# A change to a kernel

A Trainium2 kernel in raw Bass. Each change is traced through the code before it is run; then its result is given, and at the end why.

## The inputs

From the reference program:

~~~python
D_MODEL = 2048
BATCH = 1
SEQ = 512
DEPTH = 2
DEC_BATCH = 8
DEC_SEQ = 4
PAST_LEN = 4096
PAGE_SIZE = 128
PLE_DIM = 256
CONV_W = 4
EPS = 1e-6
N_EVEN = (DEPTH + 1) // 2
N_ODD = DEPTH // 2
DN_HEADS = 8
DN_DK = 128
DN_DV = 128
DN_W = DN_HEADS * DN_DV
DN_QKV = 2 * DN_HEADS * DN_DK + DN_W
DN_CHUNK = 64
GLA_HEADS = 4
GLA_DK = 128
GLA_DV = 256
GLA_KW = GLA_HEADS * GLA_DK
GLA_W = GLA_HEADS * GLA_DV
GLA_RANK = 16
GLA_GATE_NORM = 16.0
GLA_CHUNK = 16
AB_SIZES = (DN_QKV, DN_HEADS, DN_HEADS, DN_W, GLA_KW, GLA_KW, GLA_W, GLA_RANK, GLA_W)
AB_IN = sum(AB_SIZES)
AB_OUT = DN_W + GLA_W
SSD_HEADS = 16
SSD_HEADDIM = 64
SSD_W = SSD_HEADS * SSD_HEADDIM
SSD_GROUPS = 4
SSD_STATE = 64
SSD_XBC = SSD_W + 2 * SSD_GROUPS * SSD_STATE
SSD_CHUNK = 64
LRU_W = 1024
LRU_BLOCKS = 16
LRU_BS = LRU_W // LRU_BLOCKS
LRU_C = 8.0
CD_SIZES = (SSD_W, SSD_XBC, SSD_HEADS, LRU_W, LRU_W)
CD_IN = sum(CD_SIZES)
CD_OUT = SSD_W + LRU_W
kernel_name = 'hybrid_deltanet_gla_ssd_rglru_step'
~~~

The reference program's inputs, by name, type and shape:

~~~text
x_prompt: float32 [1, 512, 2048]
x_sample: float32 [8, 4, 2048]
state_dn: float32 [1, 8, 8, 128, 128]
state_dn_conv: float32 [1, 8, 3, 3072]
state_gla: float32 [1, 8, 4, 128, 256]
state_ssd: float32 [1, 8, 16, 64, 64]
state_ssd_conv: float32 [1, 8, 3, 1536]
state_lru: float32 [1, 8, 1024]
state_lru_conv: float32 [1, 8, 3, 1024]
p_prompt: float32 [2, 1, 512, 256]
p_sample: float32 [2, 8, 4, 256]
norm_g: float32 [2, 2048]
final_norm: float32 [2048]
ab_w_in: float32 [1, 2048, 7200]
dn_conv_w: float32 [1, 4, 3072]
dn_a_log: float32 [1, 8]
dn_dt_bias: float32 [1, 8]
dn_norm: float32 [1, 128]
gla_wa2: float32 [1, 16, 512]
gla_ba: float32 [1, 512]
gla_norm: float32 [1, 256]
ab_w_out: float32 [1, 2048, 2048]
cd_w_in: float32 [1, 2048, 4624]
ssd_conv_w: float32 [1, 4, 1536]
ssd_conv_b: float32 [1, 1536]
ssd_a_log: float32 [1, 16]
ssd_dt_bias: float32 [1, 16]
ssd_d: float32 [1, 16]
ssd_norm: float32 [1, 1024]
lru_conv_w: float32 [1, 4, 1024]
lru_conv_b: float32 [1, 1024]
lru_wa: float32 [1, 16, 64, 64]
lru_ba: float32 [1, 1024]
lru_wx: float32 [1, 16, 64, 64]
lru_bx: float32 [1, 1024]
lru_lambda: float32 [1, 1024]
cd_w_out: float32 [1, 2048, 2048]
ple_w_proj: float32 [2, 256, 2048]
ple_norm: float32 [2, 2048]
ple_w_gate: float32 [2, 2048, 2048]
~~~

## The kernel

This version passes the check below. Parts that the changes do not touch are left out, as marked.

~~~python
from contextlib import ExitStack
import concourse.bass as bass
from concourse import mybir
F32, F32R, BF16, U16 = mybir.dt.float32, mybir.dt.float32r, mybir.dt.bfloat16, mybir.dt.uint16
ALU = mybir.AluOpType
ACT = mybir.ActivationFunctionType
P = 128
D_MODEL, SEQ, NB, LS = 2048, 512, 8, 4
NS = NB * LS
T = SEQ + NS
NT = SEQ // P
KT = D_MODEL // P
# ... lines 13 to 15 left out
GLA_H, GLA_KW, GLA_W, GLA_R = 4, 512, 1024, 16
SSD_H, SSD_W, SSD_G, SSD_N = 16, 1024, 4, 64
SSD_XBC = SSD_W + 2 * SSD_G * SSD_N
LRU_W = 1024
# ... lines 20 to 25 stand in the diff
AB_GQ = AB_Z + DN_W
AB_GK = AB_GQ + GLA_KW
AB_GV = AB_GK + GLA_KW
AB_LR = AB_GV + GLA_W
AB_GZ = AB_LR + GLA_R
CD_XBC = SSD_W
CD_DT = CD_XBC + SSD_XBC
CD_ZL = CD_DT + SSD_H
CD_XL = CD_ZL + LRU_W
def column_tiles():
    tiles = []
# ... lines 37 to 51 stand in the diff
    order = [(j, part) for j in range(n - 2) for part in "xz"] + [(j, part) for part in "xz" for j in (n - 2, n - 1)]
    tiles += [("cd", 0, ((CD_XL if part == "x" else CD_ZL) + P * j,), "cd", ("lru", j), part) for j, part in order]
    tiles += [("cdo", 0, (P * c,), "out1", None, None) for c in range(KT)]
    tiles += [("gate", 1, (P * c,), "gate1", None, None) for c in range(KT)]
    return tiles
# ... lines 57 to 64 left out
def gla_groups(h):
    return ([("lg", "gl_m", 1)] if h == 0 else []) + [("qk", "gl_at", 1)] + [(f"l{l}", "gl_at", l + 2) for l in range(7)] + \
           [("kt", "gl_kend", 1), ("v0", "gl_v", 1), ("v1", "gl_v", 2), ("ys", "y_smp", 1 + DN_H), ("sA", "gl_s", 1), ("o0", "gl_o1", 1),
            ("o1", "gl_o1", 2)] + ([("lgn", "gl_m", 2)] if h + 1 < GLA_H else []) + [("sb0", "gl_snew", 1), ("sb1", "gl_snew", 2), ("n", "gl_ln", 1)]
# ... lines 69 to 75 stand in the diff
PER_UNIT = {"dn_ln": 3, "dn_kb": 2, "dn_x": 6, "dn_tt": 6, "dn_u": 5, "dn_s": 4, "gl_at": 8, "gl_v": 2, "gl_o1": 2,
            "gl_snew": 2, "gl_um": 1, "gl_ed": 7, "gl_E": 7, "gl_qkt": 7, "gl_osq": 2, "sp_D": 2, "bc_b": 2,
            "bc_cb": 4, "tail_copied": 1, "nrm_ln": 1}
UNITS = [("ab_rows", 0)] + [("dn", h) for h in range(DN_H)] + [("gla", h) for h in range(GLA_H)] + [("ab_tail", 0)]
UNITS_CD = [("cd_rows", 0), ("bc", 0)] + [("ssd", p) for p in range(SSD_H // 2)] + \
           [("lru", j) for j in range(LRU_W // P)] + [("cd_tail", 0)]
def group_table():
# ... lines 83 to 85 left out
    def once(unit, name, reader):
        count[reader] = count.get(reader, 0) + 1
        add(unit, name, reader, count[reader])
    for t in range(NT + 1):
        if t == NT:
            once(("setup", 0), "pv", "in_copied")
        for i in range(2):
            once(("setup", 0), f"x{t}{i}", "in_copied")
    once(("norm", 0), "n", "nrm_ln")
    once(("setup", 0), "h0", "in_copied")
    once(("setup", 0), "h1", "in_copied")
# ... lines 97 to 102 stand in the diff
                add(unit, n, r, PER_UNIT.get(r, 1) * h + i)
        if kind == "gla":
            for n, r, i in gla_groups(h):
                add(unit, n, r, PER_UNIT.get(r, 1) * h + i)
        if kind == "ab_tail":
            for i in range(3):
                once(unit, f"t{i}", "tail_copied")
    for layer in range(2):
        if layer:
# ... lines 112 to 117 stand in the diff
                    add(unit, "bt", "bc_b", 1)
                    add(unit, "bts", "bc_b", 2)
                    for g in range(4):
                        add(unit, f"cb{g}", "bc_cb", g + 1)
                if kind == "ssd":
# ... lines 123 to 153 left out
PARAM_ROWS = {
# ... lines 155 to 158 left out
PARAM_DMAS = len(PARAM_ROWS) + 7
# ... lines 160 to 166 left out
def trunk(nc, I, O):
    with ExitStack() as ctx:
        def sb(name, shape, dt=F32):
            return ctx.enter_context(nc.sbuf_tensor(name, shape, dt))
        S = {n: ctx.enter_context(nc.semaphore("s_" + n)) for n in SEMS}
        psd = [ctx.enter_context(nc.psum_tensor(f"psd{i}", [P, 1024], F32)) for i in range(2)]
        psw = [ctx.enter_context(nc.psum_tensor(f"psw{i}", [P, 1024], F32)) for i in range(2)]
        xh, xl = sb("xh", [P, KT, T], F32R), sb("xl", [P, KT, T], F32R)
        arena = sb("arena", [P, KT * T])
        KH = KT // 2
# ... lines 177 to 182 stand in the diff
        rawsR = sb("rawsR", [P, 6 * T], F32R)
        with nc.sbuf_tensor("mix", [P, 5 * T], F32) as mix:
            pass
        mixR = sb("mixR", [P, 5 * T], F32R)
        stage = mix[:, 3 * T:5 * T].rearrange("p (e t) -> p e t", e=2)
        extra = sb("extra", [P, 4 * T])
        sbuf = sb("states", [P, 2048])
# ... lines 190 to 193 left out
        rowG, rowB, rowlr = (mix[:, T * i:T * i + T] for i in range(3))
        ident, ones = sb("ident", [P, P]), sb("ones", [P, P])
        cb16 = sb("cb16", [P, 14 * P + P + P + 32 + T + 8 * 32 + 8], BF16)
        c32 = sb("c32", [P, 6 * 32 + 2 + 4], BF16)
        masks = sb("masks", [P, CUT + NS], BF16)
        sel = sb("sel", [P, 2, 4, 32])
        cst = sb("cst", [P, 8])
        egt = sb("egt", [P, SSD_H * 12 + 8])
# ... lines 202 to 207 stand in the diff
        mine2, mine4 = c32[:, 6 * 32:6 * 32 + 2], c32[0:64, 6 * 32 + 2:6 * 32 + 6]
        MX = cb16[:, 0:7 * P].rearrange("p (l j) -> p l j", l=7)
        MT = cb16[:, 7 * P:14 * P].rearrange("p (l j) -> p l j", l=7)
        o16 = 14 * P
        ib16, negm, negs = cb16[:, o16:o16 + P], cb16[:, o16 + P:o16 + 2 * P], cb16[:, o16 + 2 * P:o16 + 2 * P + NS]
# ... lines 213 to 215 left out
        rowm = cb16[0:NS, o16 + T + NB * NS:o16 + T + NB * NS + NB]
# ... lines 217 to 251 left out
        def bc4(ap):
            return ap.unsqueeze(1).broadcast_to([ap.shape[0], NT, ap.shape[1]])
# ... lines 254 to 257 left out
        TILES = column_tiles()
# ... lines 259 to 264 left out
        ROWS = {t[3]: d for d, t in enumerate(TILES) if t[5] == "rows"}
        RAW = {}
# ... lines 267 to 269 left out
        DIRECT = {d: i for u in (("dn", 0), ("bc", 0)) for i, d in enumerate(RAW[u, "x"])}
# ... lines 271 to 274 left out
        def raw_tile(u, part="x", i=0):
            at = DIRECT[RAW[u, part][i]]
# ... lines 277 to 281 left out
        for units in (UNITS, UNITS_CD):
            tiles = [d for u in units for part in "xvz" for d in RAW.get((u, part), []) if d not in DIRECT]
# ... lines 284 to 393 left out
        def y_out(t):
            if t == 2:
                return sbuf[:, :]
            return (raws, extra, None, w_raw[:, :].rearrange("p r k n -> p (r k n)"))[t][:, 0:D_MODEL]
        def token_rstd(t, n):
# ... lines 399 to 404 stand in the diff
        @block.sync
        def _(sp):
            def load_x(t):
                _, n = tok(t)
                src = I["x_prompt"][0, P * t:P * t + P] if t < NT else I["x_sample"].rearrange("b s d -> (b s) d")
                for dst, c0, c1 in x_parts(t):
                    sp.dma_start(dst[0:n, 0:P * (c1 - c0)], src[:, P * c0:P * c1]).then_inc(S[f"xy_loaded{t}"], 16)
            for t in range(3):
                load_x(t)
            for q in range(NQ * len(TILES)):
                if q == 2:
                    load_x(3)
                    load_x(4)
# ... lines 418 to 424 stand in the diff
                                 src.rearrange("(k p) n -> p k n", p=P)).then_inc(S[f"w_landed{q % NW}"], 16)
            for t in (0, 2):
                for half in range(2):
                    sp.wait_ge(S["out_dve"], 2 * (t // 2) + half + 1)
                    cs = slice(1024 * half, 1024 * half + 1024)
# ... lines 430 to 436 left out
        landed, count = [], [0] * NW
        for q in range(NQ * len(TILES)):
            count[q % NW] += 16 * len(TILES[q // NQ][2])
            landed.append(count[q % NW])
# ... lines 441 to 446 stand in the diff
                r = q % NW
                ph = phases.index(TILES[d][3])
                if k == 0 and d >= 2:
                    pe.wait_ge(S[f"dense_read{d % 2}"], d // 2)
                if d == first[TILES[d][3]]:
                    pe.wait_ge(S["x_ready"], KT * ph + k + 1)
# ... lines 453 to 458 stand in the diff
                                       x[:, k, HALF * half:HALF * (half + 1)],
                                       start=(k == 0 and i == 0), stop=(k == KT - 1 and i == 2))
                mm.then_inc(S["slice_done"], 1)
            def fill(to):
# ... lines 463 to 465 left out
            def group(u, name):
                if (u, name) in target:
                    fill(target[u, name])
                g = NO[u, name]
                if g >= 2:
                    _, _, reader, value = GROUPS[g - 2]
                    pe.wait_ge(S[reader], value)
                return psw[g % 2]
            def all_tokens(W, lhsT, rhs, **kw):
                pe.matmul(W[:, SEQ - CUT:SEQ], lhsT, rhs[:, 0:CUT], **kw)
                return pe.matmul(W[:, SEQ:SEQ + T - CUT], lhsT, rhs[:, CUT:T], **kw)
# ... lines 477 to 491 left out
            def small_blocks(W, lhsT, rhs, samples):
                for t, j in TILES32:
                    rows, c = slice(32 * j, 32 * j + 32), slice(32 * t, 32 * t + 32)
# ... lines 495 to 534 left out
            def norm(i):
                W = group(("norm", i), "n")
                pe.wait_ge(S["sq_added"], i + 1)
                if i == 0:
                    pe.matmul(W[:, SEQ - CUT:SEQ], ones[:, :], rstd[:, 0:CUT], start=True, stop=True)
                    pe.matmul(W[:, SEQ:SEQ + CUT], ones[:, :], rstd[:, CUT:SEQ], start=True, stop=True)
                    pe.matmul(W[:, SEQ + CUT:SEQ + CUT + NS], ones[0:NS, :], rstd[0:NS, SEQ:T], start=True,
# ... lines 542 to 547 stand in the diff
                st = slot(4)
                for t in range(NT):
                    pe.transpose(W[:, P * t:P * t + P], st[:, P * t:P * t + P], ident[:, :])
                four_times(W[:, SEQ:SEQ + P], st[:, SEQ:T], ident[:, :]).then_inc(S["work_ready"], 1)
            def one_row(h, beta=0):
                return onehot[:, beta, h:h + 1].broadcast_to([P, P]), rowR[:, :]
            def decay_exponents(u, name, h):
                W = group(u, name)
                sel, rows = one_row(h)
# ... lines 557 to 560 left out
            def dn(h):
# ... lines 562 to 571 left out
                all_tokens(W, ones[:, :], slot(6), start=True, stop=True).then_inc(S["work_ready"], 1)
                W = group(u, "ssk")
                all_tokens(W, ones[:, :], slot(7), start=True, stop=True).then_inc(S["work_ready"], 1)
                W = group(u, "gbc")
                pe.wait_ge(S["rows_split"], 1)
                all_tokens(W, *one_row(h), start=True, stop=True).then_inc(S["work_ready"], 1)
                W = group(u, "bbc")
                all_tokens(W, *one_row(h, 1), start=True, stop=True).then_inc(S["work_ready"], 1)
# ... lines 580 to 688 left out
            def gla(h):
# ... lines 690 to 694 left out
                SS = extra[:, 0:1024].rearrange("p (t e) -> p t e", t=NT)
# ... lines 696 to 740 left out
            def bc():
# ... lines 742 to 760 left out
            def ssd(p):
# ... lines 762 to 871 left out
            pe.wait_ge(S["consts_loaded"], 16)
            pe.wait_ge(S["dve_chain"], 1)
            for t in range(NT + 1):
                _, n = tok(t)
                if t == NT:
                    W = group(u, "pv")
                    pe.wait_ge(S["params_loaded"], 16 * len(PARAM_ROWS))
# ... lines 879 to 894 left out
            pe.wait_ge(S["params_loaded"], PARAM_DMAS * 16)
# ... lines 896 to 901 left out
            for i in range(8):
                mm = pe.transpose(W[:, 512 + 32 * i:512 + 32 * i + 32], sbuf[0:32, 1024 + P * i:1024 + P * i + P],
                                  ident[0:32, 0:32])
            mm.then_inc(S["work_ready"], 1)
# ... lines 906 to 911 stand in the diff
                elif u[0] == "gla":
                    gla(u[1])
# ... lines 914 to 918 left out
            gate(0)
            fill(first_slice("cd") + SL - 1)
# ... lines 921 to 926 stand in the diff
                              stop=True).then_inc(S["work_ready"], 1)
                    columns_of_rows(u)
                elif u[0] == "bc":
                    bc()
# ... lines 931 to 943 left out
        def _(act):
            at, chained, stores, split, loaded = [0], [0], [0], [0, 0], [0, 0]
            def link(ins):
                chained[0] += 1
                ins.then_inc(S["act_chain"], 1)
                act.wait_ge(S["act_chain"], chained[0])
            def split_hi(q):
# ... lines 951 to 956 stand in the diff
                if d in staged:
                    i, e, n = staged[d]
                    act.wait_ge(S[f"dense_read{d % 2}"], d // 2 + 1)
# ... lines 960 to 970 left out
            def group(u, name):
                skip(u, name)
                g = NO[u, name]
                act.wait_ge(S["work_ready"], g + 1)
                return psw[g % 2]
# ... lines 976 to 982 left out
            def rstd_of(W, out, ready, value, done, ln):
                act.activation(out, W[:, WT], ACT.Ln, bias=cst[:, 0:1], scale=ready).then_inc(ln, 1)
                act.wait_ge(ln, value)
                act.activation(out, out, ACT.Exp, scale=-0.5).then_inc(done, 1)
            def square(i, c, before=None):
                if i % 2:
                    d = first[f"out{i // 2}"] + c
                    act.wait_ge(S[f"dense_read{d % 2}"], d // 2 + 1)
# ... lines 991 to 996 left out
                dst = sbuf[:, T:2 * T] if c == 0 else extra[:, T * (2 + c % 2):T * (3 + c % 2)]
                act.activation(dst, hT(c), ACT.Square).then_inc(S["nrm_sq"], 1)
# ... lines 999 to 1001 left out
            def hi_part(ph, c, y=None):
                if ph:
                    act.wait_ge(S["slice_done"], first_slice(phases[ph]) - SL + c + 1)
                src = norm_scale(ph)
                if src is None:
                    act.copy(xh[:, c, :], y).then_inc(S["x_hi"], 1)
                else:
                    act.mul(xh[:, c, :], hT(c), src[:, c:c + 1]).then_inc(S["x_hi"], 1)
            def last_tile(ph, square_of):
# ... lines 1011 to 1013 left out
                    hi_part(ph, c)
                fill(base + SL)
# ... lines 1016 to 1027 stand in the diff
                rows_tail(DN_H, 1, small[H, 0:1], small[H, 1:2], slot(5), SL * (d + 1) + 2)
            def rows_tail(nh, n, bias, alog, a, base):
                H = slice(0, nh)
# ... lines 1031 to 1038 left out
            def columns_of_rows(u):
                W = group(u, "c0")
                act.copy(cols[:, :, :], W[:, 0:SEQ + P].rearrange("p (t c) -> p t c", t=NT + 1)).then_inc(S["rows_copied"], 1)
            def decays(W, dst, col, done):
# ... lines 1043 to 1045 left out
                act.activation(dst[0:NS, SEQ:T], W[0:NS, SEQ:T], ACT.Exp, bias=cols[0:NS, NT, col:col + 1]).then_inc(done, 1)
# ... lines 1047 to 1049 left out
                act.wait_ge(S["dn_silu"], h + 1)
                act.activation(slot(6, 2), slot(0, 2), ACT.Square).then_inc(S["dn_sq"], 1)
            def dn(h):
# ... lines 1053 to 1059 stand in the diff
                if h:
                    act.wait_ge(S["dn_y"], h)
                act.activation(slot(3), W[:, WT], ACT.Ln, bias=cst[:, 0:1]).then_inc(S["dn_ln"], 1)
                W = group(u, "ssk")
                act.activation(slot(4), W[:, WT], ACT.Ln, bias=cst[:, 0:1]).then_inc(S["dn_ln"], 1)
# ... lines 1065 to 1070 left out
                act.activation(slot(5), W[:, WT], ACT.Exp).then_inc(S["dn_eg"], 1)
# ... lines 1072 to 1078 left out
                def u_copy(t):
                    W = group(u, f"u{t}")
                    act.copy(uu[:, P * t:P * t + P], W[:, 0:P]).then_inc(S["dn_u"], 1)
                u_copy(0)
                W = group(u, "ys")
                act.copy(extra[:, 1664:2176], W[:, 0:512]).then_inc(S["y_smp"], 1)
                W = group(u, "us")
                act.copy(uu[:, SEQ:SEQ + P], W[:, 0:P]).then_inc(S["dn_u"], 1)
# ... lines 1087 to 1100 left out
            def gate_logs(u, name, h):
                W = group(u, name)
                act.activation(slot(5), W[:, WT], ACT.Abs, bias=pvc("gla_ba", h)).then_inc(S["gl_abs"], 1)
# ... lines 1104 to 1114 left out
            def gla(h):
# ... lines 1116 to 1133 left out
                act.copy(kend, W[:, 0:SEQ + P]).then_inc(S["gl_kend"], 1)
                for e in range(2):
                    W = group(u, f"v{e}")
                    ec = slice(P * e, P * e + P)
                    act.copy(vt[:, :, ec], W[:, 0:SEQ + P].rearrange("p (t c) -> p t c", t=NT + 1)).then_inc(S["gl_v"], 1)
                W = group(u, "ys")
                act.copy(extra[:, 1536:2048], W[:, 0:512]).then_inc(S["y_smp"], 1)
# ... lines 1141 to 1156 left out
            def bc():
# ... lines 1158 to 1164 left out
                act.copy(Bt[:, 0:NT, :], W[:, :].rearrange("p (t n) -> p t n", t=NT)).then_inc(S["bc_b"], 1)
                W = group(u, "bts")
                act.copy(Bt[:, NT, :], W[:, 0:256]).then_inc(S["bc_b"], 1)
                act.wait_ge(S["bc_conv"], 2)
                act.activation(slot(2, 2), slot(2, 2), ACT.Silu).then_inc(S["bc_silu"], 1)
                for g in range(SSD_G):
                    W = group(u, f"cb{g}")
                    act.copy(slot(4 + g)[:, 0:SEQ], W[:, 0:SEQ])
                    act.copy(slot(4 + g)[0:NS, SEQ:T], W[0:NS, SEQ:T]).then_inc(S["bc_cb"], 1)
            def ssd(p):
                u = ("ssd", p)
                if p == 0:
                    fill(target[u, "start"])
# ... lines 1178 to 1184 stand in the diff
                    decays(W, slot(i), 2 * p + i, S["sp_D"])
                W = group(u, "ebc")
                act.activation(arena[:, 6176:6176 + T], W[:, WT], ACT.Exp).then_inc(S["sp_ebc"], 1)
# ... lines 1188 to 1192 left out
                act.copy(extra[:, 512:768], W[:, 0:256]).then_inc(S["y_smp"], 1)
# ... lines 1194 to 1204 left out
            def lru(j):
# ... lines 1206 to 1211 left out
                act.activation(lru_slot(j, 1), W[:, WT], ACT.Sigmoid, bias=pvc("lru_ba", j)).then_inc(S["lr_r"], 1)
                W = group(u, "i")
                act.activation(lru_slot(j, 2), W[:, WT], ACT.Sigmoid, bias=pvc("lru_bx", j)).then_inc(S["lr_i"], 1)
# ... lines 1215 to 1226 left out
                    act.activation(raw_tile(("lru", n), "z"), raw_tile(("lru", n), "z"), ACT.Silu).then_inc(S["cd_z"], 1)
# ... lines 1228 to 1236 left out
            def tail(u, first_group):
                for n in range(3):
                    rows = 36 if (u[0], n) == ("cd_tail", 2) else 27
# ... lines 1240 to 1344 left out
            for t in range(NT + 1):
# ... lines 1346 to 1348 left out
                if t == NT:
# ... lines 1350 to 1352 left out
                    act.copy(pv[:, 2 * P:2 * P + 124], W[:, 2 * P:2 * P + 124]).then_inc(S["in_copied"], 1)
                for i in range(2):
                    W = group(u, f"x{t}{i}")
                    dst = arena[:, :].rearrange("p (c t) -> p c t", c=KT)[:, 8 * i:8 * i + 8, c0:c0 + n]
                    act.copy(dst, W[:, :].rearrange("p (c t) -> p c t", c=8)[:, :, 0:n]).then_inc(S["in_copied"], 1)
# ... lines 1358 to 1372 left out
            act.copy(hist[:, 0:24, 0:24], W[:, 0:768].rearrange("p (i r) -> p i r", i=24)[:, :, 0:24]).then_inc(S["in_copied"], 1)
            W = group(u, "h1")
            act.copy(hist[:, 24:36, 0:24], W[:, 0:288].rearrange("p (i r) -> p i r", i=12))
            act.copy(hist[:, 36:44, 0:32], W[:, 512:768].rearrange("p (i r) -> p i r", i=8)).then_inc(S["in_copied"], 1)
# ... lines 1377 to 1393 left out
            fill(first_slice("cd") + SL)
            norm(2)
            for u in UNITS_CD:
                if u[0] == "cd_rows":
# ... lines 1398 to 1404 stand in the diff
                    act.activation(small[H, 20:28], rowG[H, SEQ:T].rearrange("p (b i) -> p b i", b=NB)[:, :, LS - 1],
                                   ACT.Exp).then_inc(S["eg_rows"], 1)
                    W = group(u, "eg")
                    act.copy(egt[:, 0:SSD_H * 12], W[:, 0:SSD_H * 12]).then_inc(S["rows_copied"], 1)
# ... lines 1409 to 1425 left out
        def _(dve):
            at, chained, evac, split, used = [0], [0], [0], [0, 0], set()
            def go(ins):
                chained[0] += 1
                ins.then_inc(S["dve_chain"], 1)
            def wait_chain():
                dve.wait_ge(S["dve_chain"], chained[0])
            def link(ins):
                go(ins)
# ... lines 1435 to 1448 stand in the diff
                    if u in CD:
                        m = CD.index(u)
# ... lines 1451 to 1453 left out
                if d in staged:
                    _, e, n = staged[d]
                    dst = stage[:, e, :]
                    if n > 16:
                        dve.wait_ge(S[f"stage_stored{e}"], n - 16)
                if d in (first["ab"], first["cd"]):
                    dve.wait_ge(S["nrm_rstd"], 1 if d == first["ab"] else 3)
                dve.tensor_tensor(dst, psd[d % 2][:, D0:D0 + T], rstd[:, :], ALU.mult)\
                   .then_inc(S[f"dense_read{d % 2}"], 1)
# ... lines 1463 to 1472 left out
            def group(u, name):
                skip(u, name)
                g = NO[u, name]
                dve.wait_ge(S["work_ready"], g + 1)
                return psw[g % 2]
# ... lines 1478 to 1484 left out
            def lo_part(ph, c, y=None):
                dve.wait_ge(S["x_hi"], KT * ph + c + 1)
                src = norm_scale(ph)
                if src is None:
                    dve.tensor_tensor(xl[:, c, :], y, xh[:, c, :].bitcast(F32), ALU.subtract).then_inc(S["x_ready"], 1)
# ... lines 1490 to 1549 left out
            def by_token(dst, W, col, width=P, nh=1, done=None):
# ... lines 1551 to 1553 left out
                ins = dve.tensor_tensor(view(dst, NT + 1), view(W[:, 0:SEQ + P], NT + 1),
# ... lines 1555 to 1576 left out
            def to_chunk_end(rows, dst, G, done):
                for a, b, n, m in ((0, SEQ, NT, P), (SEQ, T, NB, LS)):
                    g = G[0:rows, a:b].rearrange("p (t i) -> p t i", t=n)
                    ins = dve.tensor_tensor(dst[0:rows, a:b].rearrange("p (t i) -> p t i", t=n),
# ... lines 1581 to 1585 left out
            def rows_g(nh, n, bias, a, base):
                H = slice(0, nh)
# ... lines 1588 to 1600 left out
            def rows_ab():
# ... lines 1602 to 1608 left out
                direct_tile(("dn", 0), 0, lambda i, w: pvc("dn_conv_w", 24 * w + 8 * i), None, S["dn_conv"])
                H = slice(0, DN_H)
# ... lines 1611 to 1623 left out
            def rows_cd():
# ... lines 1625 to 1628 left out
                H = slice(0, SSD_H)
# ... lines 1630 to 1639 left out
                eg = slot(11)[H, 0:SSD_H * 12].rearrange("p (h c) -> p h c", h=SSD_H)
# ... lines 1641 to 1646 left out
            def dn(h):
# ... lines 1648 to 1766 left out
            def gla(h):
# ... lines 1768 to 1773 left out
                SS = extra[:, 0:1024].rearrange("p (t e) -> p t e", t=NT)
# ... lines 1775 to 1834 left out
                for t in range(1, NT):
                    ins = dve.scalar_tensor_tensor(SS[:, t, :], SS[:, t - 1, :], eG[:, P * t + P - 1:P * t + P],
# ... lines 1837 to 1852 left out
                for i in range(2):
# ... lines 1854 to 1856 left out
                    half = sbuf[:, 1024 * i:1024 * i + 1024]
# ... lines 1858 to 1867 left out
            def bc():
# ... lines 1869 to 1873 left out
                for pair in (0, 1):
                    tiles = (2 * pair, 2 * pair + 1)
# ... lines 1876 to 1884 left out
            def ssd(p):
# ... lines 1886 to 1916 left out
                for e in range(2):
                    go(dve.tensor_tensor(slot(e)[:, 0:SEQ], slot(e)[:, 0:SEQ], slot(4 + g)[:, 0:SEQ], ALU.mult))
                    ins = dve.tensor_tensor(slot(e)[0:NS, SEQ:T], slot(e)[0:NS, SEQ:T], slot(4 + g)[0:NS, SEQ:T], ALU.mult)
# ... lines 1920 to 1925 left out
                eg = egt[hp, 24 * p:24 * p + 24].rearrange("p (h c) -> p h c", h=2)
                for t in range(NT):
# ... lines 1928 to 1930 left out
                    ins = dve.tensor_tensor(SS[hp, P * t + P:P * t + 2 * P], SS[hp, P * t + P:P * t + 2 * P],
# ... lines 1932 to 1953 left out
                if e2:
# ... lines 1955 to 1959 left out
                    for e in range(2):
                        ye = extra[:, 1024 + T * e:1024 + T * (e + 1)]
                        ins = dve.scalar_tensor_tensor(ye, ye, pvc("ssd_norm", p - 1 + e), raws[:, 5 * T:6 * T], ALU.mult,
# ... lines 1963 to 2010 left out
                    dve.tensor_tensor(lru_slot(n, 1), lru_slot(n, 6), raw_tile(("lru", n), "z"), ALU.mult).then_inc(S["lr_y"], 1)
# ... lines 2012 to 2026 left out
            def out_proj(layer):
                for c in range(KT):
# ... lines 2029 to 2033 left out
                    dve.wait_ge(S["slice_done"], tile_end(d))
                    if c % 4 == 0:
                        dve.wait_ge(S[f"h_loaded{c // 4}"], 16 * (layer + 1))
                    dve.tensor_tensor(hT(c), hT(c), psd[d % 2][:, D0:D0 + T], ALU.add)\
                       .then_inc(S[f"dense_read{d % 2}"], 1)
# ... lines 2039 to 2044 left out
            def gate(layer):
                u = ("gate", layer)
                for c in range(KT):
# ... lines 2048 to 2052 left out
                    dve.wait_ge(S["slice_done"], SL * (d + 1))
# ... lines 2054 to 2060 left out
                    dve.tensor_tensor(e, psd[d % 2][:, D0:D0 + T], rstd[:, :], ALU.mult)\
                       .then_inc(S[f"dense_read{d % 2}"], 1)
# ... lines 2063 to 2071 left out
                    dve.tensor_tensor(e, e, W[:, WT], ALU.mult).then_inc(S["gate_read"], 1)
# ... lines 2073 to 2077 left out
                        dve.wait_ge(S["gate_done"], KT + c + 1)
                        dve.tensor_scalar(e, hT(c), pvc("final_norm", c), None, ALU.mult).then_inc(S["y_done"], 1)
# ... lines 2080 to 2085 stand in the diff
            go(dve.memset(rowR[:, :].bitcast(F32), 0.0))
            go(dve.memset(onehot[:, :, :].bitcast(F32), 0.0))
            wait_chain()
            dve.wait_ge(S["consts_loaded"], 16)
            for base in range(0, P, 32):
                go(dve.tensor_copy(onehot[base:base + SSD_H, base // 64, :], ident[base:base + SSD_H, base:base + SSD_H]))
            dve.wait_ge(S["pool_chain"], 1)
# ... lines 2093 to 2117 left out
            lam = pvc("lru_lambda", 0, 8)
            link(dve.tensor_scalar(small[:, 56:64], lam, -1.0, 0.0, ALU.mult, ALU.max))
# ... lines 2120 to 2145 stand in the diff
                    gla(u[1])
                else:
# ... lines 2148 to 2167 left out
        def _(pool):
            chained, reads = [0], [0]
            def link(ins):
                chained[0] += 1
                ins.then_inc(S["pool_chain"], 1)
                pool.wait_ge(S["pool_chain"], chained[0])
            def load_raws(u, part="x"):
                tiles = RAW[u, part]
                n, at = len(tiles), sum(len(RAW.get((u, p), [])) for p in "xvz"["xvz".index(part)::-1][1:])
# ... lines 2177 to 2183 left out
            def sample_rows(u, n, tile, src=0):
# ... lines 2185 to 2187 left out
                for i in range(n):
# ... lines 2189 to 2193 left out
                    ins = pool.tensor_copy(smp[:, i, :, TAPS - 1:], x[:, SEQ:T].rearrange("p (b s) -> p b s", b=NB))
                    if i == n - 1 or u[0] == "bc" and i == 1:
                        ins.then_inc(S["smp_ready"], 1)
# ... lines 2197 to 2201 left out
                        tails(x, tile(i), 1 if u[0] in ("bc", "ssd") and i == n - 1 else 0)
            def tails(x, tile, last):
                link(pool.tensor_copy(hist[:, tile, 0:3], x[:, SEQ - 3:SEQ]))
                ins = pool.tensor_copy(hist[:, tile, 3:27].rearrange("p (b r) -> p b r", b=NB),
                                       x[:, SEQ:T].rearrange("p (b s) -> p b s", b=NB)[:, :, 1:])
                if last:
                    reads[0] += 1
                    ins.then_inc(S["x_read"], 1)
                    pool.wait_ge(S["x_read"], reads[0])
                else:
# ... lines 2212 to 2217 stand in the diff
            pool.wait_ge(S["in_copied"], X_COPIED)
            arena3 = arena[:, :].rearrange("p (c t) -> p c t", c=KT)
# ... lines 2220 to 2226 left out
            for dst, c0 in ((raws[0:24, 3 * T:3 * T + 1536], 0), (sbuf[0:24, 0:1024], 1536), (extra[0:24, SSD_XBC:SSD_XBC + 512], 2560)):
                pool.dma_start(dst, dnc[:, c0:c0 + dst.shape[1]]).then_inc(S["params_loaded"], 16)
            pool.dma_start(extra[0:24, 0:SSD_XBC], I["state_ssd_conv"][0].rearrange("b r c -> (b r) c"))\
                .then_inc(S["params_loaded"], 16)
            pool.dma_start(sbuf[0:24, 1024:2048], I["state_lru_conv"][0].rearrange("b r c -> (b r) c"))\
                .then_inc(S["params_loaded"], 16)
            pool.dma_start(sbuf[24:32, 1024:2048], I["state_lru"][0]).then_inc(S["params_loaded"], 16)
            pool.dma_start(cb16[:, :], I["cb"]).then_inc(S["params_loaded"], 16)
# ... lines 2235 to 2238 left out
            for e in range(2):
                pool.dma_start(egt[64 * e:64 * e + 64, SSD_H * 12:SSD_H * 12 + 8],
# ... lines 2241 to 2246 stand in the diff
                if c > 1:
                    pool.wait_ge(S["sq_summed"], (KT - 2) * (i - 1) + c - 1)
# ... lines 2249 to 2280 left out
            def dn(h):
# ... lines 2282 to 2306 left out
            def gla(h):
# ... lines 2308 to 2330 left out
            def ssd(p):
# ... lines 2332 to 2339 left out
                for base in (0, 32):
                    ins = pool.tensor_copy(selp[base:base + SSD_H, :].rearrange("p (h e) -> p h e", h=2),
# ... lines 2342 to 2363 left out
                for i in range(2):
                    eg = egt[hp, 12 * (2 * p + i) + 4:12 * (2 * p + i) + 12].unsqueeze(2).broadcast_to([SSD_N, NB, SSD_N])
                    ins = pool.tensor_tensor(Sn[:, :, i, :], Sin[:, :, i, :], eg, ALU.mult)
# ... lines 2367 to 2424 left out
            for u in UNITS_CD:
# ... lines 2426 to 2435 left out
                elif u[0] == "cd_tail":
# ... lines 2437 to 2442 left out
                    l0 = 2048
# ... lines 2444 to 2470 left out
def _constants():
# ... lines 2472 to 2480 left out
    negm = np.where(j < i, -1e30, 0.0)
    s = np.arange(NS)
    negs = np.zeros((P, NS))
# ... lines 2484 to 2488 left out
    rowm = np.zeros((P, NB))
# ... lines 2490 to 2509 left out
~~~

## The check

Each version is built for the chip and then run in the instruction-level simulator with its race detector on. The run must end, and the outputs must be finite and agree with the reference within bounds. A version can fail by a data race, a semaphore race, a deadlock, NaN or inf, wrong values, a read of memory that it has not written, or a refusal by the build. The simulator fills memory that was never written with NaN and refuses most reads of bytes that still belong to an earlier tile.

## Change 1, to the kernel above

~~~diff
--- before.py
+++ after.py
@@ -20,6 +20,7 @@
 TAPS = 4
 HALF = T // 2
 D0 = SEQ - HALF
+ROW_COLS = 32
 CUT = SEQ // 2
 WT = slice(SEQ - CUT, SEQ - CUT + T)
 AB_BETA, AB_A, AB_Z = DN_QKV, DN_QKV + DN_H, DN_QKV + 2 * DN_H
@@ -37,15 +38,15 @@
     for h in range(DN_H):
         tiles += [("ab", 0, (c + P * h,), "ab", ("dn", h), part)
                   for c, part in ((0, "x"), (DN_W, "x"), (2 * DN_W, "x"), (AB_Z, "z"))]
-    tiles.insert(1, ("ab", 0, (AB_BETA, AB_A, AB_LR, AB_LR), "ab", None, "rows"))
+    tiles.insert(1, ("ab", 0, (AB_BETA, AB_LR), "ab", None, "rows"))
     for h in range(GLA_H):
         tiles += [("ab", 0, (c,), "ab", ("gla", h), part)
                   for c, part in ((AB_GQ + P * h, "x"), (AB_GK + P * h, "x"), (AB_GV + 2 * P * h, "v"),
                                   (AB_GV + 2 * P * h + P, "v"), (AB_GZ + 2 * P * h, "z"), (AB_GZ + 2 * P * h + P, "z"))]
     tiles += [("abo", 0, (P * c,), "out0", None, None) for c in range(KT)]
     tiles += [("gate", 0, (P * c,), "gate0", None, None) for c in range(KT)]
-    tiles += [("cd", 0, (CD_DT,), "cd", None, "rows")]
-    tiles += [("cd", 0, (CD_XBC + SSD_W + P * c,), "cd", ("bc", 0), "x") for c in range(4)]
+    bc = [("cd", 0, (CD_XBC + SSD_W + P * c,), "cd", ("bc", 0), "x") for c in range(4)]
+    tiles += bc[:1] + [("cd", 0, (CD_DT,), "cd", None, "rows")] + bc[1:]
     for p in range(SSD_H // 2):
         tiles += [("cd", 0, (c + P * p,), "cd", ("ssd", p), part) for c, part in ((CD_XBC, "x"), (0, "z"))]
     n = LRU_W // P
@@ -69,7 +70,7 @@
 def ssd_groups(p):
     return [("dmA", "sp_D", 1), ("dmB", "sp_D", 2), ("ebc", "sp_ebc", 1), ("xt", "sp_v", 1), ("sP", "sp_s", 1),
             ("ss", "sp_snew", 1), ("ys", "y_smp", 1 + DN_H + GLA_H), ("i", "sp_i", 1), ("o", "sp_o", 1)] + ([("n", "sp_ln", 1)] if p % 2 else [])
-FILL = {("cd_rows", "eg"): 5.0, (("dn", 0), "ssq"): 11.0, ("bc", "bt"): 4.0, ("dn", "ssq"): 8.0, ("dn", "o"): 3.0, ("dn", "dm"): 1.8, ("dn", "kk"): 2.0, ("dn", "x1"): 1.5, ("dn", "x3"): 1.3, ("dn", "x5"): 1.6, ("gla", "l0"): 2.0, ("gla", "o0"): 2.0, ("gla", "o1"): 1.5, ("gla", "qk"): 2.0, ("ssd", "i"): 1.5, ("ssd", "sP"): 1.5, ("ssd", "n"): 1.3, ("lru", "i"): 1.1}
+FILL = {("ab_rows", "rq"): 0.15, ("cd_rows", "rq"): 0.5, ("cd_rows", "eg"): 5.0, (("dn", 0), "ssq"): 11.0, ("bc", "bt"): 4.0, ("dn", "ssq"): 8.0, ("dn", "o"): 3.0, ("dn", "dm"): 1.8, ("dn", "kk"): 2.0, ("dn", "x1"): 1.5, ("dn", "x3"): 1.3, ("dn", "x5"): 1.6, ("gla", "l0"): 2.0, ("gla", "o0"): 2.0, ("gla", "o1"): 1.5, ("gla", "qk"): 2.0, ("ssd", "i"): 1.5, ("ssd", "sP"): 1.5, ("ssd", "n"): 1.3, ("lru", "i"): 1.1}
 LEAD = {"dn": lambda h: 36 - 2 * max(0, h - 1), "gla": lambda h: (34, 28, 24, 20)[h], "bc": lambda _: 4,
         "ssd": lambda p: 30 - 2 * p, "lru": lambda j: (16, 14, 13, 12, 11, 10, 10, 10)[j]}
 EARLY = (14, 8)
@@ -97,6 +98,7 @@
     for unit in UNITS:
         kind, h = unit
         if kind == "ab_rows":
+            once(unit, "rq", "rows_copied")
             once(unit, "c0", "rows_copied")
         if kind == "dn":
             for n, r, i in dn_groups():
@@ -112,6 +114,7 @@
             for unit in UNITS_CD:
                 kind, h = unit
                 if kind == "cd_rows":
+                    once(unit, "rq", "rows_copied")
                     once(unit, "eg", "rows_copied")
                     once(unit, "c0", "rows_copied")
                 if kind == "bc":
@@ -177,6 +180,8 @@
         QH, NW = KT // 4, 6
         NQ = KT // QH
         w_raw = sb("w_raw", [P, NW, QH, P])
+        with nc.sbuf_tensor("w_full", [P, NW, QH, P], F32) as w_full:
+            pass
         w_hi, w_lo = sb("w_hi", [P, NW, QH, P], F32R), sb("w_lo", [P, NW, QH, P], F32R)
         with nc.sbuf_tensor("raws", [P, 6 * T], F32) as raws:
             pass
@@ -202,6 +207,7 @@
         small = sb("small", [P, 64])
         selp = sb("selp", [P, P], F32R)
         rowR, onehot = sb("rowR", [P, T], F32R), sb("onehot", [P, 2, SSD_H], F32R)
+        gather = sb("gather", [P, P])
         rstd = sb("rstd", [P, T])
         wa2 = sb("wa2", [P, GLA_KW])
         C32 = c32[:, 0:6 * 32].rearrange("p (l j) -> p l j", l=6)
@@ -399,6 +405,8 @@
             return small[0:n, 44 + t:45 + t] if t < NT else small[0:n, 43:44]
         def y_tokens(t):
             return arena[:, :].rearrange("p (c t) -> p c t", c=KT)[:, :, P * t:P * t + P]
+        def used_columns(q):
+            return ROW_COLS if TILES[q // NQ][5] == "rows" else P
         block = ctx.enter_context(nc.Block())
         W_DRAM = {"ab": I["ab_w_in"], "abo": I["ab_w_out"], "gate": I["ple_w_gate"], "cd": I["cd_w_in"],
                   "cdo": I["cd_w_out"]}
@@ -418,7 +426,7 @@
                 name, layer, starts, *_ = TILES[q // NQ]
                 if q >= NW:
                     sp.wait_ge(S["lo_ready"], q - NW + 1)
-                width = P // len(starts)
+                width = used_columns(q) // len(starts)
                 for i, c in enumerate(starts):
                     src = W_DRAM[name][layer, P * QH * (q % NQ):P * QH * (q % NQ + 1), c:c + width]
                     sp.dma_start(w_raw[:, q % NW, :, width * i:width * (i + 1)],
@@ -441,6 +449,14 @@
         @block.tensor
         def _(pe):
             at = [0]
+            def rows_slice(out, k, r):
+                quarter, s = k // QH, k % QH
+                x, half = (xh, xl)[s // 2], slice(HALF * (s % 2), HALF * (s % 2 + 1))
+                for j in range(QH):
+                    mm = pe.matmul(out[32 * j:32 * j + 32, D0 + half.start:D0 + half.stop], w_full[:, r, j, 0:ROW_COLS],
+                                   x[:, QH * quarter + j, half].bitcast(F32),
+                                   start=(quarter == 0 and s < 2), stop=(quarter == NQ - 1 and s >= 2))
+                mm.then_inc(S["slice_done"], 1)
             def dense_slice(n):
                 d, k = ORDER[n]
                 q = NQ * d + k // QH
@@ -453,6 +469,9 @@
                 if k % QH == 0:
                     pe.wait_ge(S["lo_ready"], q + 1)
                 out = psd[d % 2]
+                if TILES[d][5] == "rows":
+                    rows_slice(out, k, r)
+                    return
                 for i, (w, x) in enumerate(((w_hi, xh), (w_hi, xl), (w_lo, xh))):
                     for half in range(2):
                         mm = pe.matmul(out[:, D0 + HALF * half:D0 + HALF * (half + 1)], w[:, r, k % QH, :],
@@ -542,6 +561,11 @@
                               stop=True).then_inc(S["work_ready"], 1)
                     return
                 all_tokens(W, ones[:, :], sbuf[:, T:2 * T], start=True, stop=True).then_inc(S["work_ready"], 1)
+            def gathered_rows(u, d):
+                W = group(u, "rq")
+                pe.wait_ge(S["pool_chain"], 2)
+                pe.wait_ge(S[f"dense_read{d % 2}"], d // 2 + 1)
+                all_tokens(W, gather[:, :], rowG[:, :], start=True, stop=True).then_inc(S["work_ready"], 1)
             def columns_of_rows(u):
                 W = group(u, "c0")
                 pe.wait_ge(S["rows_ready"], 1 if u[0] == "ab_rows" else 2)
@@ -906,6 +930,7 @@
             pe.wait_ge(S["params_loaded"], PARAM_DMAS * 16)
             for u in UNITS:
                 if u[0] == "ab_rows":
+                    gathered_rows(u, ROWS["ab"])
                     columns_of_rows(u)
                 elif u[0] == "dn":
                     dn(u[1])
@@ -921,6 +946,7 @@
             norm(2)
             for u in UNITS_CD:
                 if u[0] == "cd_rows":
+                    gathered_rows(u, ROWS["cd"])
                     W = group(u, "eg")
                     pe.wait_ge(S["eg_rows"], 2)
                     pe.matmul(W[:, 0:SSD_H * 12], ones[0:SSD_H, :], slot(11)[0:SSD_H, 0:SSD_H * 12], start=True,
@@ -951,6 +977,9 @@
                 act.wait_ge(S[f"w_landed{q % NW}"], landed[q])
                 if q >= NW:
                     act.wait_ge(S["slice_done"], quarter_end(q - NW))
+                if TILES[q // NQ][5] == "rows":
+                    act.copy(w_full[:, q % NW, :, 0:ROW_COLS], w_raw[:, q % NW, :, 0:ROW_COLS]).then_inc(S["hi_ready"], 1)
+                    return
                 act.copy(w_hi[:, q % NW], w_raw[:, q % NW]).then_inc(S["hi_ready"], 1)
             def store_tile(d):
                 stores[0] = d + 1
@@ -1016,12 +1045,16 @@
                 for c in range(KH, KT - 1):
                     hi_part(ph, c)
                 square_of(KT - 1, lambda: hi_part(ph, KT - 1))
+            def gathered_rows(u, n):
+                W = group(u, "rq")
+                act.copy(rowlr[:, :], W[:, WT]).then_inc(S["rows_copied"], 1)
+                act.wait_ge(S["rows_copied"], n)
             def rows_ab():
                 d = ROWS["ab"]
                 fill(SL * (d + 1) + 2)
                 act.wait_ge(S["rows_loaded"], 16 * ROW_DMAS)
                 act.wait_ge(S["h_stored"], 64)
-                act.wait_ge(S[f"dense_read{d % 2}"], d // 2 + 1)
+                gathered_rows(("ab_rows", 0), 1)
                 H = slice(0, DN_H)
                 act.activation(rowB[H, :], rowlr[0:DN_H, :], ACT.Sigmoid).then_inc(S["rows_act"], 1)
                 link(act.activation(slot(5)[H, :], rowlr[32:32 + DN_H, :], ACT.Identity))
@@ -1053,7 +1086,7 @@
                 u = ("dn", h)
                 if h == 0:
                     fill(target[u, "start"] + KH)
-                    act.wait_ge(S["rows_copied"], 1)
+                    act.wait_ge(S["rows_copied"], 2)
                     silu_squares(0)
                 uu = extra[:, 0:640]
                 W = group(u, "ssq")
@@ -1178,7 +1211,7 @@
                     free(u)
                     act.wait_ge(S["sp_conv"], 1)
                     act.activation(ssd_x(0), ssd_x(0), ACT.Silu).then_inc(S["sp_silu"], 1)
-                    act.wait_ge(S["rows_copied"], 3)
+                    act.wait_ge(S["rows_copied"], 5)
                     act.wait_ge(S["bc_cb"], 4)
                 for i, n in enumerate(("dmA", "dmB")):
                     W = group(u, n)
@@ -1398,7 +1431,7 @@
                     d = ROWS["cd"]
                     fill(SL * (d + 1) + 2)
                     act.wait_ge(S["h_stored"], 128)
-                    act.wait_ge(S[f"dense_read{d % 2}"], d // 2 + 1)
+                    gathered_rows(u, 3)
                     H = slice(0, SSD_H)
                     rows_tail(SSD_H, 2, small[H, 10:11], small[H, 11:12], rowlr, SL * (d + 1) + 2)
                     act.activation(small[H, 16:20], rowG[H, 0:SEQ].rearrange("p (t i) -> p t i", t=NT)[:, :, P - 1], ACT.Exp)
@@ -1435,14 +1468,15 @@
                 wait_chain()
             def split_lo(q):
                 dve.wait_ge(S["hi_ready"], q + 1)
-                dve.tensor_tensor(w_lo[:, q % NW], w_raw[:, q % NW], w_hi[:, q % NW].bitcast(F32),
+                n, r = used_columns(q), q % NW
+                dve.tensor_tensor(w_lo[:, r, :, 0:n], w_raw[:, r, :, 0:n], w_hi[:, r, :, 0:n].bitcast(F32),
                                   ALU.subtract).then_inc(S["lo_ready"], 1)
             def evacuate(d):
                 evac[0] = d + 1
                 if TILES[d][3] not in ("ab", "cd"):
                     return
                 dve.wait_ge(S["slice_done"], tile_end(d))
-                dst = rowlr[:, :]
+                dst = rowG[:, :]
                 if d in DIRECT:
                     dst = raws[:, T * DIRECT[d]:T * DIRECT[d] + T]
                     u, part = TILES[d][4], TILES[d][5]
@@ -2080,6 +2114,23 @@
                 if layer == 0:
                     dve.wait_ge(S["gate_done"], KT)
                     lo_part(3, KT - 1)
+            def constants():
+                dve.wait_ge(S["params_loaded"], PARAM_DMAS * 16)
+                go(dve.tensor_copy(masks[:, 0:CUT].rearrange("p (i j) -> p i j", i=2), negm.unsqueeze(1).broadcast_to([P, 2, P])))
+                go(dve.tensor_copy(masks[:, CUT:CUT + NS], negs))
+                for j in range(4):
+                    r = slice(32 * j, 32 * j + 32)
+                    go(dve.tensor_copy(C32[r, 0, :], MT[r, 0, 32 * j:32 * j + 32]))
+                    go(dve.tensor_copy(C32[r, 1, :], ib16[r, 32 * j:32 * j + 32]))
+                    go(dve.tensor_copy(C32[r, 2:6, :], MX[r, 1:5, 32 * j:32 * j + 32]))
+                    go(dve.tensor_copy(mine2[r], rowm[:, 2 * j:2 * j + 2]))
+                    if j < 2:
+                        go(dve.tensor_copy(mine4[r], rowm[:, 4 * j:4 * j + 4]))
+                wait_chain()
+                for m in range(2):
+                    go(dve.tensor_tensor(sel[:, m], bc4(C32[:, 1, :]), mine2[:, m:m + 1].unsqueeze(2).broadcast_to([P, 4, 32]),
+                                         ALU.mult))
+                wait_chain()
             dve.memset(ones[:, :], 1.0)
             dve.memset(cst[:, 0:1], EPS)
             go(dve.memset(cst[:, 1:2], 1.0))
@@ -2120,26 +2171,11 @@
             link(dve.tensor_tensor(small[:, 56:64], small[:, 56:64], small[:, 48:56], ALU.add))
             link(dve.tensor_scalar(small[:, 56:64], small[:, 56:64], 8.0, None, ALU.mult))
             link(dve.tensor_scalar(small[:, 48:56], small[:, 56:64], -1.0, None, ALU.mult))
-            dve.wait_ge(S["params_loaded"], PARAM_DMAS * 16)
-            go(dve.tensor_copy(masks[:, 0:CUT].rearrange("p (i j) -> p i j", i=2), negm.unsqueeze(1).broadcast_to([P, 2, P])))
-            go(dve.tensor_copy(masks[:, CUT:CUT + NS], negs))
-            for j in range(4):
-                r = slice(32 * j, 32 * j + 32)
-                go(dve.tensor_copy(C32[r, 0, :], MT[r, 0, 32 * j:32 * j + 32]))
-                go(dve.tensor_copy(C32[r, 1, :], ib16[r, 32 * j:32 * j + 32]))
-                go(dve.tensor_copy(C32[r, 2:6, :], MX[r, 1:5, 32 * j:32 * j + 32]))
-                go(dve.tensor_copy(mine2[r], rowm[:, 2 * j:2 * j + 2]))
-                if j < 2:
-                    go(dve.tensor_copy(mine4[r], rowm[:, 4 * j:4 * j + 4]))
-            wait_chain()
-            for m in range(2):
-                go(dve.tensor_tensor(sel[:, m], bc4(C32[:, 1, :]), mine2[:, m:m + 1].unsqueeze(2).broadcast_to([P, 4, 32]),
-                                     ALU.mult))
-            wait_chain()
             for u in UNITS:
                 if u[0] == "ab_rows":
                     rows_ab()
                     skip(u, "c0")
+                    constants()
                 elif u[0] == "dn":
                     dn(u[1])
                 elif u[0] == "gla":
@@ -2212,6 +2248,7 @@
                     link(ins)
             pool.memset(selp[:, :].bitcast(F32), 0.0)
             pool.memset(small[:, :], 0.0)
+            pool.memset(gather[:, :], 0.0)
             link(pool.memset(hist[:, :, :], 0.0))
             for name, (col, row, n) in PARAM_ROWS.items():
                 pool.dma_start(cols[row:row + n, col, :], as_rows(I[name])).then_inc(S["params_loaded"], 16)
@@ -2241,6 +2278,12 @@
                                I["ssd_d"].rearrange("a (p e) -> e a p", e=2)[e].partition_broadcast(64), allow_slow_non_contiguous=True)\
                     .then_inc(S["rows_loaded"], 16)
             pool.dma_start(wa2[64:64 + GLA_R, :], I["gla_wa2"][0]).then_inc(S["rows_loaded"], 16)
+            pool.wait_ge(S["consts_loaded"], 16)
+            for j in range(4):
+                r = slice(32 * j, 32 * j + 32)
+                for to, at, n in ((0, 0, 16), (32, 8, 8), (64, 16, 16)):
+                    ins = pool.tensor_copy(gather[r, to:to + n], ident[r, 32 * j + at:32 * j + at + n])
+            link(ins)
             def add_square(i, c):
                 acc = sbuf[:, T:2 * T]
                 pool.wait_ge(S["nrm_sq"], KT * (i - 1) + c + 1)
~~~

### Trace

1. The hunks, in order.
- `ROW_COLS = 32`: new constant.
- `column_tiles`: the ab rows tile has 2 starts instead of 4; the cd rows tile moves behind the first bc tile.
- `FILL` and `group_table`: new group "rq" in ab_rows and cd_rows, reader `rows_copied`.
- `w_full`: new F32 tensor [P, 6, 4, 128], opened and closed just before `w_hi`, `w_lo`.
- `gather`: new [P, P] F32 tensor. `used_columns`: 32 for rows tiles.
- SP: the weight DMA `width` narrows for rows tiles.
- PE: `rows_slice` (reads `w_full`, `xh`/`xl`, writes `psd`); `gathered_rows` (reads `gather`, `rowG`, writes `psw`).
- ACT: `split_hi` writes `w_full`; `gathered_rows` writes `rowlr`; two `dense_read` waits removed; `rows_copied` waits become 2 and 5.
- DVE: `split_lo` narrows to n columns; default `dst` becomes `rowG`; the mask block moves into `constants()`.
- Pool: memset and twelve copies into `gather`, one more `link`.

2. Weight DMA. For ab, `width` = 32 // 2 = 16: columns 0:16 hold beta (8) and a (8, since `AB_A` = `AB_BETA` + `DN_H`), columns 16:32 hold lr. For cd, width 32 from `CD_DT`: 16 dt columns, then 16 columns of zl, in bounds. `landed` adds `16 * len(starts)`, which follows the two DMAs per quarter. `w_raw[:, r, :, 0:32]` is fully written before `act.copy` reads it, behind `w_landed`.

3. Where does `w_full` lie? It is freed on leaving its `with`, and `w_hi` is allocated next with the same size, 6·4·128·4 = 12288 bytes per partition. `raws`/`rawsR` and `mix`/`mixR` use the same idiom for aliasing, so `w_full` and `w_hi` are two names for the same bytes. It costs no space. `gather` adds 512 bytes; the total cannot be formed, as allocations are left out.

4. Who writes the bytes `split_lo` reads, under the name it reads them by? The ab rows tile is d = 1, NQ = 4, so q = 4, 5, 6, 7 and r = 4, 5, 0, 1.
- ACT, q = 4: `act.copy(w_full[:, q % NW, :, 0:ROW_COLS], ...)`, increments `hi_ready`, then `return`. `w_hi` is not written.
- DVE, q = 4: waits `hi_ready` ≥ 5, then reads `w_hi[:, r, :, 0:n].bitcast(F32)` with r = 4, n = 32.
- Tile 0 used q = 0..3, slots 0..3. Slot 4 of `w_hi` has had no write under that name, and the bytes read were last written as `w_full`.
- q = 5, slot 5: the same. q = 6 and 7: slots 0 and 1 were written as `w_hi`, then columns 0:32 were overwritten as `w_full`.
The order is sound and the difference is 0 on the chip. The simulator refuses most reads of bytes that belong to another tile, and this read is one on every schedule. The bitcast changes the dtype of the view; the tensor is still `w_hi`. Do `raws`/`rawsR` show a cross-name read is tolerated? The printed lines show `dst = raws[...]` written and `raws[:, 5 * T:6 * T]` read under one name; the uses of `rawsR` are left out, so they neither clear nor confirm it. Finding: a read of another tile's bytes at q = 4.

5. Reuse of the slots. At q = 10, slot 4, `act.copy(w_hi[:, q % NW], ...)` writes the whole slot, after `slice_done` reaches `quarter_end(4)`. PE and DVE then read `w_hi` as written. PE's read of `w_full[:, r, j, 0:32]` follows `lo_ready` ≥ q + 1, which follows `hi_ready`; the name matches the writer.

6. `rows_slice`, PSUM. D0 = 512 − 272 = 240. Half 0 covers columns 240:512 (bank 0), half 1 covers 512:784 (bank 1); neither crosses a bank. k = 0: xh, half 0, `start` true for j = 0..3, partitions 32j. k = 1: xh, half 1, start. k = 2, 3: xl, accumulate. k = 9: quarter 2, s = 1, no flags. k = 14, 15: stop. The Trainium skill, "PSUM — Partial Sum Buffer", states that a first matmul clears bits over its bank only on the quadrants it writes, so each bank × quadrant gets one start and 7 accumulations. The four writes are column tiles of one row tile, which may share a bank. Operands are both F32, K = 128, M = 32. Partition 96 is a listed tile position.

7. Is x ready when read? Slice k waits `x_ready` ≥ KT·ph + k + 1 only for the first tile of a phase, yet `rows_slice` at k = 0 reads chunks 0..3. The ab rows tile is second, and the reorder makes the cd rows tile second. The preceding tile waited for all 16 chunks, if `ORDER` finishes its slices first; `ORDER` is left out.

8. Values. Quadrant j holds the sum over chunks 4·quarter + j. `gather[32j + at + i, to + i]` = 1 for (0, 0, 16), (32, 8, 8), (64, 16, 16). Output rows 0:16 sum weight columns 0:16, rows 32:40 take a, rows 64:80 take lr, matching `rowlr[0:DN_H]`, `rowlr[32:32 + DN_H]` and `wa2[64:...]`. All 128 partitions of `psd` are written, so `rowG` is full and finite. Whether left-out lines read rows 96:112, earlier a second lr copy and now zero, cannot be seen.

9. `rows_copied`: ab rq 1, c0 2, cd rq 3, eg 4, c0 5. The waits 1, 2, 3, 5 agree. The removed `dense_read` waits are replaced by a chain: PE waits `dense_read`, ACT waits `work_ready`. Later DVE writes to `rowG` are in left-out lines.

10. `gather` on Pool. The memset precedes the `hist` link, so `pool_chain` = 1 covers it, and DVE's wait for 1 keeps its meaning. The copies wait `consts_loaded`. Their column ranges 0:16, 32:40, 64:80 are disjoint. Only the last copy increments, to 2, which PE waits for. The Trainium skill, "GPSIMD Engine Reference", gives FIFO order per core only, not across cores; the last copy covers partitions 96:128, but completion needs all eight cores to signal, each after its earlier work. A detector complaint is possible, and later than step 4.

11. `constants()` keeps its `params_loaded` wait and both `wait_chain()` calls. It now runs after `rows_ab`; PE's reads of `masks` and `sel` are left out, so their ordering is open. Any fault there comes in `dn(0)`, after q = 4.

12. Weighing. No printed operand breaks a hardware rule. The read of `w_hi` slot 4 in `split_lo(4)`, over bytes written only as `w_full`, is certain and occurs during the first weight tiles. The possible races of steps 9 to 11 come later. The forecast is a refused read of another tile's data.

Verdict before the run: it reads memory that it has not written, or goes out of bounds (chance of passing: 22 in 100).

### Result

The version read memory that it had not written, or went out of bounds.

~~~text
RuntimeError: Attempt to read data for sbuf tensor w_hi (id: 11) accessed memory that's potentially conflicting with
  - w_full (line 183, 
~~~

## Trying a fix

Step 4 found this: the refused read of `w_hi` is in `split_lo`, over bytes that `split_hi` wrote as `w_full`, opened at line 183. The cut message names no slot. A repair can read through the writer's name and keep the `lo_ready` increment.

~~~diff
--- before.py
+++ after.py
@@ -1470,5 +1470,6 @@
                 dve.wait_ge(S["hi_ready"], q + 1)
                 n, r = used_columns(q), q % NW
-                dve.tensor_tensor(w_lo[:, r, :, 0:n], w_raw[:, r, :, 0:n], w_hi[:, r, :, 0:n].bitcast(F32),
+                hi = w_full[:, r, :, 0:n] if n < P else w_hi[:, r, :, 0:n].bitcast(F32)
+                dve.tensor_tensor(w_lo[:, r, :, 0:n], w_raw[:, r, :, 0:n], hi,
                                   ALU.subtract).then_inc(S["lo_ready"], 1)
             def evacuate(d):
~~~

For rows tiles the subtraction now reads `w_full`, the name ACT wrote, behind the same `hi_ready` wait; its zeros in `w_lo` go unread, and `lo_ready` keeps its count. Later tiles write the whole slot as `w_hi` before reading it. No space is added. The first fault may have hidden others: the `pool_chain` count, or the order of `constants()` against unseen readers. These leave a moderate risk. Chance of passing: 73 in 100.

The patched version passed the check.

The run confirms that reading `w_full` for rows tiles satisfies the check; the patched version was not run on a chip. The patch only quiets the check: addresses, order and values stay the same. It gives up no part of the change, and the subtraction into `w_lo` for rows tiles remains, though nothing reads its result. The forecast's risks in left-out lines were guesses, and none came up in this run.

## Why change 1 failed

The deciding rule comes from the check: most reads under one name of bytes that belong to another tensor are refused, whatever the order or the values. In the kernel before the change, `act.copy(w_hi[:, q % NW], w_raw[:, q % NW])` protected the read, since it wrote every slot under the name that `split_lo` reads.

By the code only the checker objects: `hi_ready` orders the read after the copy, and `rows_slice` reads `w_full`, not the `w_lo` written here. A chip run: not run.

The trace in hindsight. Step 4 decided it, with step 3 supplying the aliasing, which was inferred from allocation order and fits the message. Step 4's q = 4 remains likely, since no slot is named.

Steps 7, 8, 9 and 11 left points open on left-out lines, and step 10 left a detector complaint on `gather` possible. The patched version keeps the lines in question, and the check passed with them. For `gather`, the Q7 cores are counted from the start partition of the operand, so all twelve copies, of 32 partitions each, run on the same two cores in order, and the last one's increment covers the others. On the chip: not run.

To carry over. When a change adds a second tensor name over the same SBUF bytes and switches a writer to it, list every later reader of those bytes. Check that each one uses the writer's name on that path, including a reader whose result goes unused.
